# A change to a kernel

A Trainium2 kernel in Tile. Each change is traced through the code before it is run; then its result is given, and at the end why.

## The inputs

From the reference program:

~~~python
D_MODEL = 1024
BATCH = 1
SEQ = 1024
DEPTH = 1
CHUNK = 64
LEFT_CHUNKS = 8
BAND = (LEFT_CHUNKS + 1) * CHUNK
ATT_HEADS = 8
ATT_HEAD_DIM = 64
ATT_WIDTH = ATT_HEADS * ATT_HEAD_DIM
MAX_REL_DIST = 128
SGU_CHUNK = 128
SGU_GROUPS = 4
SGU_WIDTH = 512
SGU_GROUP_DIM = SGU_WIDTH // SGU_GROUPS
N_BRANCHES = 2
IN_WIDTH = 3 * ATT_WIDTH + 2 * SGU_WIDTH + N_BRANCHES * D_MODEL
D_FF = -(-(8 * D_MODEL) // (3 * 256)) * 256
EPS = 1e-6
kernel_name = "hybrid_chunk_attn_sgu_block"
_first_inputs = setup_inputs
_narrow_inputs = setup_inputs
~~~

The reference program's inputs, by name, type and shape:

~~~text
x: float32 [1, 1024, 1024]
norm_mix: float32 [1, 1024]
w_in: float32 [1, 1024, 4608]
att_rel_bias: float32 [1, 8, 257]
sgu_norm_gain: float32 [1, 512]
sgu_norm_bias: float32 [1, 512]
sgu_w: float32 [1, 4, 128, 128]
sgu_b: float32 [1, 4, 128]
w_br_att: float32 [1, 512, 1024]
w_br_sgu: float32 [1, 512, 1024]
b_gate: float32 [1, 2, 1024]
w_out: float32 [1, 1024, 1024]
norm_ffn: float32 [1, 1024]
w_ffn_in: float32 [1, 1024, 5632]
w_ffn_out: float32 [1, 2816, 1024]
norm_final: float32 [1024]
~~~

## The kernel

This version passes the check below. Parts that the changes do not touch are left out, as marked.

~~~python
from contextlib import ExitStack
from itertools import chain
import numpy as np
import concourse.bass as bass
import concourse.tile as tile
from concourse import mybir
from concourse._compat import with_exitstack
from concourse.masks import make_identity
F32 = mybir.dt.float32
F32R = mybir.dt.float32r
AF = mybir.ActivationFunctionType
OP = mybir.AluOpType
P = 128
D = 1024
S = 1024
KB = D // P
HALF = 512
NT = S // P
HEADS = 8
DH = 64
PAIRS = HEADS // 2
BANDT = 5
GROUPS = 4
DFF = 2816
FB = DFF // P
PARTS = 3
LAST = FB - 6 * PARTS
TAKE_F = (0, 2, 1, 2, 0, 2, 3, 2, 2, 4, 2, 1)
TAKE_G = (0, 2, 1, 1, 1, 3, 2, 2, 2, 2, 2, 1, 1, 1, 1, 1, 1, 2, 1, 1, 2, 0, 3)
EARLY = (0, 0, 0, 2, 2, 0, 0)
POOL_LO = (0, 2, 6)
SUMS = (0, 0, 1, 2, 2, 2, 0, 1, 3, 3, 1, 0, 1, 0, 0, 0, 0, 0, 0, 0)
LAZY = (0, 0, 1, 1, 1, 1, 1, 1, 1, 1, 1, 1, 1, 1, 1, 1, 1, 1, 1, 1)
TAKE = (2, 2, 1, 1, 1, 1, 1, 1, 1, 1, 1, 1, 1, 1, 1, 1, 1, 1, 1, 1)
LOW_G = ((0, 1, 1, 1, 0, 1, 0, 1, 1, 1, 0, 1, 0, 1, 1, 1, 0, 1, 0, 1, 1), (1, 0, 0, 0, 0, 1, 1, 0, 1, 0, 0, 1, 0, 0, 1, 0, 1, 1, 0, 0, 1))
SHARES = (((4, 5), (4, 4)), ((4, 3), (4, 4)), ((4, 3), (6, 4)), ((4, 4), (3, 3)))
WAKE = 18
SUM_AT, SPREAD_AT = 12, 8
EPS = 1e-6
NEG = -1e30
GELU_A = 0.044715
GELU_C = 0.7978845608028654
@with_exitstack
def encoder_block(ctx: ExitStack, tc: tile.TileContext, xT, w_in, w_v, w_vs, w_att, w_sgu, w_out,
                  w_ffn_in, w_ffn_out, rel, sgu_wT, sgu_rows, sgu_b, vecs, out):
    nc = tc.nc
    PSUM = bass.MemoryType.PSUM
    const = ctx.enter_context(tc.tile_pool(name="const", bufs=1))
    slots = ctx.enter_context(tc.tile_pool(name="slots", bufs=36))
    wpool = ctx.enter_context(tc.tile_pool(name="wpool", bufs=2))
    tmps = ctx.enter_context(tc.tile_pool(name="tmps", bufs=4))
    small = ctx.enter_context(tc.tile_pool(name="small", bufs=4))
    dram = ctx.enter_context(tc.tile_pool(name="dram", bufs=1, space=bass.MemoryType.DRAM))
    mixer = ctx.enter_context(ExitStack())
    more = mixer.enter_context(tc.tile_pool(name="more", bufs=4))
    ps_d = ctx.enter_context(tc.tile_pool(name="ps_d", bufs=2, space=PSUM))
    banks = ctx.enter_context(ExitStack())
    ps_w = banks.enter_context(tc.tile_pool(name="ps_w", bufs=1, space=PSUM))
    ctx.enter_context(tc.manual_schedule())
    def slot(name, shape=(P, S), dt=F32, pool=slots):
        return pool.tile(list(shape), dt, name=name, tag="slot")
    def tmp(name):
        return tmps.tile([P, HALF], F32, name=name, tag="tmp")
    halves = (slice(0, HALF), slice(HALF, S))
    psum = {"wide": ps_w, "dense": [(ps_d, "dense", 2)], "n": 0}
    def dense_ps(name):
        pools = psum["dense"]
        psum["n"] += 1
        pool, tag, bufs = pools[psum["n"] % len(pools)]
        return pool.tile([P, HALF], F32, name=name, tag=tag, bufs=bufs)
    def wide_ps(name, tag, shape=(P, S)):
        if psum["wide"] is None:
            return dense_ps(name)
        return psum["wide"].tile(list(shape), F32, name=name, tag=tag, bufs=1 + (tag == "v"))
    units = []
    def block(name, src, cols, keep=None, lo_engine=None):
        units.append(dict(name=name, src=src, cols=cols, keep=keep, lo_engine=lo_engine))
        return units[-1]
    state = {"dma": 0, "split": 0, "current": None, "due": None}
    def two_slots(name, pool=slots):
        return [slot(f"{name}_{part}", dt=F32R, pool=pool) for part in ("hi", "lo")]
    def hi_lo_slot(name):
        t = slot(name, (P, 2, HALF), F32R)
        return t[:, 0], t[:, 1]
    def weight_parts(name, pool=wpool):
        return [pool.tile([P, D], F32R, name=f"{name}_{part}", tag=part) for part in ("hi", "lo")]
    def dma_to(n):
        while state["dma"] < min(n, len(units)):
            u = units[state["dma"]]
            u["raw"] = wpool.tile([P, u["cols"]], F32, name=u["name"] + "_raw", tag="raw")
            nc.sync.dma_start(u["raw"], u["src"])
            state["dma"] += 1
    def split_unit(step):
        u = units[state["split"]]
        dma_to(state["split"] + 1)
        u["hi"], u["lo"] = (u["keep"] or weight_parts)(u["name"])
        u["hi"], u["lo"] = u["hi"][:, :u["cols"]], u["lo"][:, :u["cols"]]
        for a in range(0, u["cols"], step):
            hi, lo, raw = (u[part][:, a:min(a + step, u["cols"])] for part in ("hi", "lo", "raw"))
            nc.scalar.copy(hi, raw)
            yield 1
            (u["lo_engine"] or nc.gpsimd).tensor_tensor(out=lo, in0=raw, in1=hi.bitcast(F32), op=OP.subtract)
            yield 1
        state["split"] += 1
        state["current"] = None
    def split_to(n):
        while state["split"] < min(n, len(units)):
            drain(state["current"] or split_unit(D))
    def split_some():
        if state["current"] is None and state["split"] < min(state["due"], len(units)):
            state["current"] = split_unit(HALF)
        if state["current"] is not None:
            next(state["current"], 0)
    def split_soon(n):
        if state["due"] is None:
            split_to(n)
        else:
            state["due"] = n
    def begin(u):
        n = units.index(u)
        split_to(n + 1)
        dma_to(n + 3)
        split_soon(n + 2)
    def split(dst, src, lo_engine=None):
        hi, lo = dst
        nc.scalar.copy(hi, src)
        (lo_engine or nc.gpsimd).tensor_tensor(out=lo, in0=src, in1=hi.bitcast(F32), op=OP.subtract)
    def passes(u, k, rhs):
        hi, lo = rhs
        wh, wl = u["hi"][:, k * P:(k + 1) * P], u["lo"][:, k * P:(k + 1) * P]
        return ((wh, hi), (wh, lo), (wl, hi))
    def half_unit(u, rhs, s, ps):
        kc = len(rhs)
        for k in range(kc):
            for i, (w, x) in enumerate(passes(u, k, rhs[k])):
                nc.tensor.matmul(ps, w, x[:, s], start=k == 0 and i == 0, stop=k == kc - 1 and i == 2)
                yield
    def put_low(low):
        engine, lo, src, hi = low.pop(0)
        engine.tensor_tensor(out=lo, in0=src, in1=hi, op=OP.subtract)
    def multiply(ps, weights, blocks, first):
        wh, wl = weights
        last = len(blocks) - 1
        for k, (hi, lo) in enumerate(blocks):
            ws = slice(k * P, (k + 1) * P)
            for n, (w, x) in enumerate(((wh, hi), (wh, lo), (wl, hi))):
                nc.tensor.matmul(ps, w[:, ws], x, start=first and k == 0 and n == 0, stop=k == last and n == 2,
                                 skip_group_check=True)
    pending = []
    def late_ops(keep, n=None):
        while len(pending) > keep and n != 0:
            if next(pending[0], 0) == 0:
                pending.pop(0)
            elif n is not None:
                n -= 1
    def dense(u, rhs, evac):
        begin(u)
        for half in range(2):
            ps = dense_ps(f"{u['name']}_{half}")
            s = slice(half * HALF, (half + 1) * HALF)
            late_ops(1)
            yield from half_unit(u, rhs, s, ps)
            if half:
                split_soon(units.index(u) + 3)
            ops = evac(half, s, ps)
            if ops is not None:
                pending.append(ops)
    def take(gen, n):
        for _ in range(n):
            if next(gen, 0) == 0:
                return
    def drain(*gens):
        for g in gens:
            for _ in g:
                pass
    qw, kw, uw = {}, {}, {}
    for j in range(PAIRS):
        qw[j] = block(f"wq{j}", w_in[j], D)
        kw[j] = block(f"wk{j}", w_in[4 + j], D)
        if j == 0:
            vw = [block(f"wv{i}", w_v[i], D, keep=two_slots, lo_engine=nc.vector if i >= 2 else None) for i in range(4)]
        for g in {1: (0,), 2: (1,), 3: (2, 3)}.get(j, ()):
            uw[g] = block(f"wu{g}", w_in[8 + g], D)
    gw, bw = [], {}
    for b, wb in enumerate((w_att, w_sgu)):
        for j in range(KB):
            if b == 0 and j < 2:
                gw.append(block(f"wg{j}", w_in[12 + KB * j], D))
            bw[b, j] = block(f"wb{b}_{j}", wb[j], HALF)
            if b == 0 and j == 1:
                vsw = [block(f"wvs{i}", w_vs[i], D, keep=lambda n, i=i: two_slots(n, late if i < 3 else slots)) for i in range(4)]
    vec = const.tile([P, 40], F32, name="vec")
    nc.sync.dma_start(vec, vecs)
    g_mix, g_ffn, g_fin, b_gate = vec[:, 0:8], vec[:, 8:16], vec[:, 16:24], vec[:, 24:40]
    ident = const.tile([P, P], F32, name="ident")
    make_identity(nc, ident)
    ones = const.tile([P, 1], F32, name="ones")
    nc.gpsimd.memset(ones, 1.0)
    minus_half = const.tile([P, NT], F32, name="minus_half")
    nc.gpsimd.memset(minus_half, -0.5)
    def inverse_rms(name, ss, n):
        a = small.tile([P, n], F32, name=name + "_a", tag="rms_a")
        y = small.tile([P, n], F32, name=name + "_y", tag="rms_y")
        t = small.tile([P, n], F32, name=name + "_t", tag="rms_t")
        nc.vector.tensor_scalar(a, ss, 1.0 / D, EPS, op0=OP.mult, op1=OP.add)
        return newton(y, a, t)
    def newton(y, a, t):
        nc.gpsimd.tensor_tensor(out=y, in0=a, in1=minus_half[:, :a.shape[1]], op=OP.pow)
        nc.vector.scalar_tensor_tensor(t, y, -0.5, y, op0=OP.mult, op1=OP.mult)
        nc.vector.tensor_tensor(out=t, in0=t, in1=a, op=OP.mult)
        nc.vector.scalar_tensor_tensor(y, t, 1.5, y, op0=OP.add, op1=OP.mult)
        return y
    def sum_features(name, acc, n, tag="v"):
        ps = wide_ps(name, tag, (P, HALF if tag == "v" else S))
        for i in range(n):
            nc.tensor.matmul(ps[:, i:i + 1], acc[:, i * P:(i + 1) * P], ones, start=True, stop=True)
        return ps[:, :n]
    def spread(cols, ps, n):
        for i in range(n):
            nc.tensor.transpose(ps[:, i * P:(i + 1) * P], cols[:, i:i + 1].to_broadcast([P, P]), ident)
    xg = []
    acc = slot("acc")
    def load_x(k, parts=1):
        x.append(slot(f"x{k}"))
        xg.append((slot(f"xh{k}", dt=F32R), slot(f"xl{k}", dt=F32R)))
        for s in halves if parts == 2 else (slice(0, S),):
            nc.sync.dma_start(x[k][:, s], xT[k * P:(k + 1) * P, s])
            yield 1
            hi, lo = (part[:, s] for part in xg[k])
            nc.scalar.activation(hi, x[k][:, s], AF.Copy, scale=g_mix[:, k:k + 1])
            nc.vector.scalar_tensor_tensor(lo, x[k][:, s], g_mix[:, k:k + 1], hi.bitcast(F32),
                                           op0=OP.mult, op1=OP.subtract)
    def square_x(k):
        q = acc if k == 0 else slot(f"xq{k}")
        if k in POOL_SQUARES:
            nc.gpsimd.tensor_tensor(out=q, in0=x[k], in1=x[k], op=OP.mult)
        else:
            nc.scalar.activation(q, x[k], AF.Square)
        if k:
            nc.vector.tensor_tensor(out=acc, in0=acc, in1=q, op=OP.add)
    def load_first(c0, c1):
        s = slice(c0 * P, c1 * P)
        for u in (qw[0], kw[0]):
            if c0 == 0:
                for part in ("raw", "hi", "lo"):
                    u[part] = wpool.tile([P, D], F32 if part == "raw" else F32R, name=u["name"] + part, tag=part)
            nc.sync.dma_start(u["raw"][:, s], u["src"][:, s])
        yield 1
        for u in (qw[0], kw[0]):
            hi, lo, raw = (u[part][:, s] for part in ("hi", "lo", "raw"))
            nc.scalar.copy(hi, raw)
            nc.gpsimd.tensor_tensor(out=lo, in0=raw, in1=hi.bitcast(F32), op=OP.subtract)
    awake = wide_ps("awake", "s")[:, :P]
    warm = small.tile([P, 1], F32, name="warm", tag="warm", bufs=1)
    nc.scalar.activation(warm, ones, AF.Square)
    POOL_SQUARES = (2, 3)
    x = []
    first_x, first_w = load_x(0, 2), load_first(0, 2)
    next(first_x)
    next(first_w)
    next(first_x)
    drain(first_w, first_x, load_x(1), load_first(2, 4))
    for k in range(2, KB):
        drain(load_x(k))
        square_x(k - 2)
        if k == 2:
            drain(load_first(4, KB))
            state["dma"] = state["split"] = 2
        if k >= 6:
            split_to(k - 3)
    square_x(KB - 2)
    square_x(KB - 1)
    dma_to(6)
    split_to(6)
    for _ in range(WAKE):
        nc.tensor.transpose(awake, ident, ident)
    first = [dense_ps("q0a"), dense_ps("q0b"), *(wide_ps(f"k0{n}", "v", (P, HALF)) for n in "ab")]
    for k in range(KB):
        of_k = [(i, half, n) for i in range(2) for n in range(3) for half in range(2)]
        for i, half, n in of_k if k else sorted(of_k, key=lambda x: x[1]):
            w, b = passes((qw, kw)[i][0], k, xg[k])[n]
            nc.tensor.matmul(first[2 * i + half], w, b[:, halves[half]], start=k == 0 and n == 0,
                             stop=k == KB - 1 and n == 2)
    def project(ps, pieces, t):
        for k in range(KB):
            u, i = pieces[k // 2], k % 2
            wh, wl = (u[part][:, i * HALF:(i + 1) * HALF] for part in ("hi", "lo"))
            hi, lo = (x[:, t * P:(t + 1) * P] for x in xg[k])
            for n, (a, b) in enumerate(((hi, wh), (hi, wl), (lo, wh))):
                nc.tensor.matmul(ps, a, b, start=k == 0 and n == 0, stop=k == KB - 1 and n == 2)
                yield
    dma_to(6)
    split_to(6)
    v = [slot(f"v{i}", (P, HEADS, 2, DH), F32R) for i in range(NT)]
    rstd = slot("rstd")
    rstd_tok = const.tile([P, NT], F32, name="rstd_tok")
    def head_operands(j):
        return {n: slot(f"{n}{j}", dt=F32R) for n in ("qa", "qb", "ka", "kb")}
    def head_evac(o, a, b, scale=None):
        def evac(half, s, ps):
            t = tmp("qkt")
            if scale is None:
                nc.vector.tensor_tensor(out=t, in0=ps, in1=rstd[:, s], op=OP.mult)
            else:
                nc.vector.scalar_tensor_tensor(t, ps, scale, rstd[:, s], op0=OP.mult, op1=OP.mult)
            yield 1
            nc.scalar.copy(o[a][:DH, s], t[:DH])
            yield 1
            nc.scalar.copy(o[b][DH:, s], t[DH:])
            yield 1
            nc.gpsimd.tensor_tensor(out=o[a][DH:, s], in0=t[:DH], in1=o[a][:DH, s].bitcast(F32), op=OP.subtract)
            nc.gpsimd.tensor_tensor(out=o[b][:DH, s], in0=t[DH:], in1=o[b][DH:, s].bitcast(F32), op=OP.subtract)
        return evac
    def q_evac(o):
        return head_evac(o, "qa", "qb", DH ** -0.5)
    def k_evac(o):
        return head_evac(o, "ka", "kb")
    turned = {}
    def turn_queries(j, n):
        t = turned[j, n] = slot(f"turned{j}_{n}", (P, 2, HALF), F32R)
        for i, name in enumerate(("qa", "qb")):
            src = qk[j][name][:, halves[(n + i) % 2]]
            for to, of in ((slice(0, DH), slice(DH, P)), (slice(DH, P), slice(0, DH))):
                nc.gpsimd.tensor_copy(t[to, i], src[of].bitcast(F32))
                yield 1
    qk = {0: head_operands(0)}
    two = wide_ps("v01", "s", (P, 2, HALF))
    for t in range(NT):
        ps = dense_ps(f"v{t}") if t > 1 else two[:, t]
        matmuls = project(ps, vw, t)
        if t == 0:
            take(matmuls, SUM_AT)
            nc.vector.tensor_copy(rstd_tok, inverse_rms("rms1", sum_features("ss1", acc, NT, "t"), NT))
        elif t == 1:
            take(matmuls, SPREAD_AT)
            ps2 = wide_ps("rstd1", "t")
            spread(rstd_tok, ps2, NT)
            nc.scalar.copy(rstd, ps2)
            for evac, tiles in ((q_evac(qk[0]), first[:2]), (k_evac(qk[0]), first[2:])):
                for half in range(2):
                    drain(evac(half, halves[half], tiles[half]))
            drain(turn_queries(0, 0))
        drain(matmuls)
        if t and t % 2 == 0:
            dma_to(6 + t // 2)
            split_to(5 + t // 2)
        for n in {0: (), 1: (0, 1)}.get(t, (t,)):
            hi, lo = (v[n][:, :, part] for part in range(2))
            ps = (two[:, n] if n < 2 else ps).rearrange("p (h d) -> p h d", h=HEADS)
            nc.scalar.activation(hi, ps, AF.Copy, scale=rstd_tok[:, n:n + 1])
            nc.vector.scalar_tensor_tensor(lo, ps, rstd_tok[:, n:n + 1], hi.bitcast(F32),
                                           op0=OP.mult, op1=OP.subtract)
    att = []
    biases = {}
    band = BANDT * P
    def load_bias(h):
        b = apool.tile([P, band], F32, name=f"bias{h}", tag="bias", bufs=3)
        nc.sync.dma_start(b[:, 3 * P:], rel[h])
        biases[h] = b
    def fill_bias(h):
        b = biases[h]
        nc.scalar.copy(b[:, :3 * P], b[:, 3 * P:3 * P + 1].to_broadcast([P, 3 * P]))
        nc.gpsimd.memset(b[DH:, :64], NEG)
        nc.gpsimd.memset(b[:DH, band - 64:], NEG)
    steps = [(2 * j + n, (t + 4 * n) % NT) for j in range(PAIRS) for t in range(NT) for n in range(2)]
    live = {}
    def scores(i):
        h, t = steps[i]
        nb = min(t + 1, BANDT)
        w = nb * P
        k0 = (t + 1) * P - w
        o = qk[h // 2]
        q, k = ((o["qa"], o["ka"]), (o["qb"], o["kb"]))[h % 2]
        other = turned[h // 2, i % (2 * NT) // NT][:, h % 2]
        parts = 2 if nb == BANDT else 1
        c = w // parts
        ps = wide_ps(f"s{i}", "s", (P, 2, HALF))
        qs = slice(t * P, (t + 1) * P)
        for a in range(parts):
            ks = slice(k0 + a * c, k0 + (a + 1) * c)
            nc.tensor.matmul(ps[:, a, :c], q[:, qs], k[:, ks], start=True, stop=False)
            nc.tensor.matmul(ps[:, a, :c], other[:, t % 4 * P:(t % 4 + 1) * P], k[:, ks], start=False, stop=True)
        p = apool.tile([P, band], F32, name=f"p{i}", tag="p")
        low, tot, inv = (small.tile([P, 1], F32, name=f"{n}{i}", tag=n) for n in ("low", "tot", "inv"))
        bias = biases[h][:, band - w:]
        nc.vector.tensor_tensor_reduce(
            out=p[:, :w].rearrange("p (a c) -> p a c", a=parts), in0=ps[:, :parts, :c],
            in1=bias.rearrange("p (a c) -> p a c", a=parts), scale=-1.0, scalar=3e38,
            op0=OP.add, op1=OP.min, accum_out=low)
        live[i] = dict(p=p[:, :w], low=low, tot=tot, inv=inv, nb=nb)
    def exponents(i):
        e = live[i]
        nc.scalar.activation(e["p"], e["p"], AF.Exp, bias=e["low"], scale=-1.0, accum_out=e["tot"])
        nc.vector.reciprocal(e["inv"], e["tot"])
        nc.vector.tensor_scalar(e["p"], e["p"], e["inv"], None, op0=OP.mult)
    pairs = {}
    def turn(i):
# ... lines 398 to 403 left out
        if t % 2 == 0:
            pairs[h] = apool.tile([P, 2, band], F32R, name=f"pth{i}", tag="pth")
        hi = pairs[h][:, t % 2]
        lo = apool.tile([P, band], F32R, name=f"ptl{i}", tag="ptl")
        nc.scalar.copy(hi[:, :w], ps[:, :w])
        nc.vector.tensor_tensor(out=lo[:, :w], in0=ps[:, :w], in1=hi[:, :w].bitcast(F32), op=OP.subtract)
        e["pt"] = (pairs[h], lo)
    outs = {}
    def values(i):
        h, t = steps[i]
        e = live.pop(i)
        hi, lo = e["pt"]
# ... lines 416 to 419 left out
        for b in range(e["nb"]):
            kt = t - e["nb"] + 1 + b
            bs = slice(b * P, (b + 1) * P)
            both = c == 0 and b == 0
            w = v[kt][:, h].rearrange("p a d -> p (a d)") if both else v[kt][:, h, 0]
            nc.tensor.matmul(ps[:P if both else DH, c * P:(c + 1) * P], w, lo[:, bs], start=both, stop=False,
# ... lines 426 to 429 left out
        for kt in range(first[0], t + 1):
            w = v[kt][:, h].rearrange("p a d -> p (a d)")
            b0, b1 = ((kt - f) * P for f in first)
            if kt < first[1]:
                out, x = ps[:, :P], hi[:, 0, b0:b0 + P]
            elif kt == t:
                out, x = ps[:, P:], hi[:, 1, b1:b1 + P]
            else:
# ... lines 438 to 444 left out
    def put_values(i):
        h, t = steps[i]
        if t % 2 == 0:
            return
        ps = outs.pop(h)
        r = slice((h % 2) * DH, (h % 2) * DH + DH)
        dst = att[h // 2][r, (t - 1) * P:(t + 1) * P]
        low = apool.tile([P, 2 * P], F32, name=f"low{i}", tag="low", bufs=1)[:DH]
        nc.scalar.copy(low, ps[DH:])
        nc.vector.tensor_tensor(out=dst, in0=ps[:DH], in1=low, op=OP.add)
    def project_pair(j):
        qk[j] = head_operands(j)
        yield from dense(qw[j], xg, q_evac(qk[j]))
        yield from dense(kw[j], xg, k_evac(qk[j]))
    def gelu_ops(x):
        a = tmp("gelu")
        def cubic():
            nc.scalar.activation(a, x, AF.Square)
            yield 1
            nc.vector.tensor_scalar(a, a, GELU_A, 1.0, op0=OP.mult, op1=OP.add)
            yield 1
            nc.gpsimd.tensor_tensor(out=a, in0=a, in1=x, op=OP.mult)
            yield 1
            yield 1
        def rest(dst):
            nc.scalar.activation(a, a, AF.Tanh, scale=GELU_C)
            yield 1
            nc.vector.scalar_tensor_tensor(dst, a, 1.0, x, op0=OP.add, op1=OP.mult)
            yield 1
        return cubic, rest
    gu = []
    def project_u(g):
        def evac(half, s, ps):
            if half == 0:
                gu.append(slot(f"gu{g}", pool=more if g < 2 else slots))
            x = tmp("ux")
            nc.vector.tensor_tensor(out=x, in0=ps, in1=rstd[:, s], op=OP.mult)
            yield 1
            cubic, rest = gelu_ops(x)
            yield from cubic()
            yield from rest(gu[g][:, s])
        yield from dense(uw[g], xg, evac)
    early = {}
    def early_gate(b):
        def evac(half, s, ps):
            if half == 0:
                early[b] = slot(f"early{b}", pool=more if b else slots)
            nc.vector.tensor_tensor(out=early[b][:, s], in0=ps, in1=rstd[:, s], op=OP.mult)
            if b:
                gate_of_first(b, s)
        return evac
    def gate_of_first(b, s):
        gate = early[b][:, s]
        nc.scalar.activation(gate, gate, AF.Sigmoid, bias=b_gate[:, KB * b:KB * b + 1])
    with tc.tile_pool(name="apool", bufs=2) as apool:
# ... lines 500 to 502 left out
        filler = chain(project_pair(1), project_u(0), project_pair(2), project_u(1), project_pair(3),
                       project_u(2), project_u(3), dense(gw[0], xg, early_gate(0)))
        state["due"] = 0
        turning = turn_queries(0, 1)
        for i in range(len(steps) + 2):
            if i % (2 * NT) == 0 and i < len(steps):
                j = i // (2 * NT)
                if j == PAIRS - 1:
# ... lines 511 to 513 left out
            if i < len(steps):
                if i % (2 * NT) == 4 and j + 1 < PAIRS:
                    load_bias(2 * j + 2)
                scores(i)
                if i % (2 * NT) == 2 * NT - 2 and j + 1 < PAIRS:
                    load_bias(2 * j + 3)
            if i >= 3:
# ... lines 521 to 527 left out
            late_ops(0, 1 + (j == PAIRS - 1))
            if i % (2 * NT) in (6, 2 * NT - 1) and j + 1 < PAIRS:
                fill_bias(2 * j + 2 + i % 2)
            take(filler, share[1])
            if i % (2 * NT) == NT + 1 and j + 1 < PAIRS:
                turning = turn_queries(j + 1, 0)
            elif i and i % (2 * NT) == 0 and i < len(steps):
                turning = turn_queries(j, 1)
            take(turning, 1)
# ... lines 537 to 539 left out
        put_values(len(steps) - 1)
        attT = [two_slots(f"attT{j}") for j in range(PAIRS)]
        for s in halves:
            for j in range(PAIRS):
                split([x[:, s] for x in attT[j]], att[j][:, s], nc.gpsimd if j == 2 and s is halves[0] else nc.vector)
            drain(filler)
            late_ops(0)
            state["due"] = None
            if s is halves[0]:
                split_to(units.index(bw[0, 0]) + 2)
    late = mixer.enter_context(tc.tile_pool(name="late", bufs=6))
    psum.update(dense=[(ps_d, "dense", 2)] * 2 + [(ps_w, "v", 2)] * 2, n=-1)
    vh = []
    rows = slot("rows", (P, 2, HALF))
    nc.sync.dma_start(rows, sgu_rows.partition_broadcast(P))
    mix = slot("mix", (P, 2, GROUPS, P), pool=more)
    nc.sync.dma_start(mix[:, 0], sgu_wT)
    nc.sync.dma_start(mix[:, 1], sgu_b.partition_broadcast(P))
    def gate_values():
        for g in range(GROUPS):
            nc.gpsimd.affine_select(out=mix[:, 0, g], in_=mix[:, 0, g], pattern=[[1, P]], compare_op=OP.is_ge,
                                    fill=0.0, base=0, channel_multiplier=-1)
        split_to(units.index(vsw[-1]) + 1)
        vh.extend(slot(f"vs{i}", (P, 2, HALF)) for i in range(NT // 2))
        agg = small.tile([P, NT, 2], F32, name="agg", tag="agg", bufs=1)
        scale = small.tile([P, NT], F32, name="lnr", tag="lnr", bufs=1)
        rest = {}
        def gelu_end(t):
            y = vh[t // 2][:, t % 2]
            drain(rest.pop(t)(y))
            stats = small.tile([P, 6], F32, name=f"stats{t}", tag="stats")
            nc.vector.bn_stats(stats, y)
            nc.vector.bn_aggr(agg[:, t], stats)
        def deviations(t0, n):
            a, s = (small.tile([P, n], F32, name=f"ln{x}{t0}", tag=f"ln{x}") for x in "as")
            r = scale[:, t0:t0 + n]
            nc.vector.tensor_scalar(a, agg[:, t0:t0 + n, 1], 0.25, EPS, op0=OP.mult, op1=OP.add)
            newton(r, a, s)
            nc.vector.tensor_scalar(r, r, 0.5, None, op0=OP.mult)
        def normalize(t):
            y = vh[t // 2][:, t % 2]
            nc.vector.scalar_tensor_tensor(y, y, agg[:, t, 0:1], rows[:, 0], op0=OP.subtract, op1=OP.mult)
            nc.vector.scalar_tensor_tensor(y, y, scale[:, t:t + 1], rows[:, 1], op0=OP.mult, op1=OP.add)
        for t in range(NT):
            ps = dense_ps(f"vs{t}")
            drain(project(ps, vsw, t))
            x = tmp("vsx")
            nc.scalar.activation(x, ps, AF.Copy, scale=rstd_tok[:, t:t + 1])
            cubic, rest[t] = gelu_ops(x)
            drain(cubic())
            if t:
                gelu_end(t - 1)
# ... lines 592 to 595 left out
            if 2 < t < 5:
                after = units.index(vsw[-1]) + 1
                dma_to(after + t - 1)
                split_to(after + t - 2)
        normalize(5)
        yield 1
# ... lines 602 to 609 left out
    def mix_positions(g):
        pair = sgu[g] = two_slots(f"sgu{g}")
        mp = wide_ps(f"mix{g}", "st"[g % 2], (P, NT, P))
        for t in range(NT):
            nc.tensor.matmul(mp[:, t], vh[t // 2][:, t % 2, g * P:(g + 1) * P], mix[:, 0, g], start=True, stop=True)
        for half in range(2):
            s = slice(half * HALF, (half + 1) * HALF)
            m = tmp("mixed")
            nc.vector.tensor_tensor(out=m.rearrange("p (n t) -> p n t", n=4), in0=mp[:, 4 * half:4 * half + 4],
                                    in1=mix[:, 1, g][:, None, :].to_broadcast([P, 4, P]), op=OP.add)
            nc.vector.scalar_tensor_tensor(m, m, 0.5, gu[g][:, s], op0=OP.mult, op1=OP.mult)
            split([d[:, s] for d in pair], m)
    branch = {(b, half): [] for b in range(2) for half in range(2)}
    def of_branch(b, half, j):
        return branch[b, half][j // 2][:, j % 2]
    first_half = [None] * KB
    def split_merged(js):
        for j in js:
            if first_half[j - j % 2] is None:
                tiles = [slot(f"merged{part}{j}", (P, 2, HALF), F32R) for part in ("hi", "lo")]
                for n in range(2):
                    first_half[j - j % 2 + n] = [t[:, n] for t in tiles]
            nc.scalar.copy(first_half[j][0], of_branch(0, 0, j))
        yield 1
        for j in js:
            hi, lo = first_half[j]
            nc.vector.tensor_tensor(out=lo, in0=of_branch(0, 0, j), in1=hi.bitcast(F32), op=OP.subtract)
    def branch_evac(b, j):
        def evac(half, s, ps):
            if j % 2 == 0:
                branch[b, half].append(slot(f"br{b}_{half}_{j}", (P, 2, HALF)))
            dst = of_branch(b, half, j)
            if j:
                nc.scalar.copy(dst, ps)
            else:
                nc.vector.tensor_tensor(out=dst, in0=ps, in1=early[b][:, s], op=OP.mult)
                if b:
                    sum_ = of_branch(0, half, 0)
                    nc.gpsimd.tensor_tensor(out=sum_, in0=sum_, in1=dst, op=OP.add)
        return evac
    right_m, xn, low_m = {}, [], []
    def at(k, half):
        return xn[k][half] if k == KB - 1 else xn[k][:, halves[half]]
    def put_m(name, k, src, tiles, n, engine=nc.vector):
        hi, lo = (t[:, n] for t in tiles)
        right_m.setdefault(name, []).append((hi, lo))
        nc.scalar.copy(hi, src)
        low_m.append((engine, lo, src, hi.bitcast(F32)))
        if len(low_m) > 1:
            put_low(low_m)
    def minus(dst, a, b):
        nc.vector.tensor_tensor(out=dst, in0=a, in1=b, op=OP.subtract)
    def gate_operands():
        raw, tiles = [], None
        for k in range(KB):
            raw.append(slot(f"xn{k}", pool=late if k < 6 else more))
            nc.sync.dma_start(raw[k], xT[k * P:(k + 1) * P, :])
        def norm(k, s):
            last = k == KB - 1
            dst = tmp("xn7")[:, :] if last and s == halves[1] else raw[k][:, s]
            nc.vector.scalar_tensor_tensor(dst, raw[k][:, s], g_mix[:, k:k + 1], rstd[:, s], op0=OP.mult, op1=OP.mult)
            return dst
        xn.append(norm(0, slice(0, S)))
        yield 1
        for k in range(KB):
            if k + 2 < KB:
                xn.append(norm(k + 1, slice(0, S)))
                yield 1
            elif k + 2 == KB:
                xn.append([norm(k + 1, s) for s in halves])
                yield 1
            name = "b11" if k < 4 else "b21"
            if k % 2 == 0:
                tiles = [slot(f"{name}{x}{k}", (P, 2, HALF), F32R) for x in "hl"]
            put_m(name, k, at(k, 0), tiles, k % 2, nc.gpsimd if k % 2 else nc.vector)
            yield 1
        for k in range(4):
            if k % 2 == 0:
                tiles = [slot(f"t1{x}{k}", (P, 2, HALF), F32R) for x in "hl"]
            minus(at(k, 0), at(k, 1), at(k, 0))
            put_m("t1", k, at(k, 0), tiles, k % 2, nc.gpsimd if k % 2 else nc.vector)
            yield 1
        put_low(low_m)
# ... lines 693 to 704 left out
    def other_operands_m():
        tiles = []
        for k in range(4):
            tiles.append([slot(f"t23{x}{k}", (P, 2, HALF), F32R, pool=more if k == 0 and x == "h" else slots) for x in "hl"])
            put_m("t2", k, at(k, 0), tiles[k], 0)
            yield 1
# ... lines 711 to 719 left out
        put_low(low_m)
    for half, s in enumerate(halves):
        gate_of_first(0, s)
    ending = iter(())
    for j in range(KB):
        if j == 1:
            for n, _ in enumerate(dense(gw[1], xg, early_gate(1))):
                if n % 12 == 11:
                    split_to(units.index(vsw[n // 12]) + 1)
        for n, _ in enumerate(dense(bw[0, j], attT, branch_evac(0, j))):
            if n % 4 == 3:
                next(ending, 0)
        if j == 1:
            ending = gate_values()
            next(ending)
        for g in {4: (0,), 5: (1,), 6: (2, 3)}.get(j, ()):
            mix_positions(g)
# ... lines 737 to 739 left out
    ps_f = ctx.enter_context(tc.tile_pool(name="ps_f", bufs=6, space=PSUM))
    psum.update(wide=None, dense=[(ps_f, "dense", 6)] * 6 + [(ps_d, "dense", 2)] * 2, n=-1)
    order_m = [(p[0], int(p[1])) for p in "11 12 21 61 51 71 22 41 31 62 13 52 72 23 42 32 63 53 73 33 43".split()]
    order_m += [(p, j) for j in range(4, KB) for p in "1625734"]
    moving = {"1": "b11", "2": "b21", "3": "b22", "4": "t4", "5": "t1", "6": "t2", "7": "t3"}
    bank_of = {"1": ("c1", True), "2": ("c1", False), "5": ("c3", True), "3": ("c3", False),
               "6": ("c2", True), "7": ("c2", False), "4": ("c2", False)}
    raws_m, parts_m, state_m = {}, {}, {"next": 0}
    live_m = {j: {} for j in range(1, KB)}
    def load_gate(b, j, half=None):
        if j < KB:
            src = w_in[12 + KB * b + j]
            if b:
                raws_m[b, j, half] = places[:, half]
                nc.sync.dma_start(raws_m[b, j, half], src[:, halves[half]])
            else:
                t = wpool.tile([P, D], F32, name=f"wg{b}_{j}", tag="raw")
                nc.sync.dma_start(t, src)
                raws_m[b, j, 0], raws_m[b, j, 1] = (t[:, s] for s in halves)
    def prepare_m(n):
        while state_m["next"] < min(n, len(order_m)):
            i = state_m["next"]
            p, j = order_m[i]
            if i % 2 == 0:
                parts_m[i // 2] = weight_parts(f"wm{i}")
            a11, a12, a21, a22 = (raws_m.get((b, j, half)) for b in range(2) for half in range(2))
            def combine(dst, op, x, y):
                nc.vector.tensor_tensor(out=dst, in0=x, in1=y, op=op)
                return dst
            if p == "6":
                live_m[j]["s3"] = combine(late.tile([P, HALF], F32, name=f"s3_{j}", tag="s3", bufs=1), OP.subtract, a11, a21)
                combine(a21, OP.add, a21, a22)
                src = combine(a11, OP.subtract, a21, a11)
            elif p == "3":
                src = combine(a12, OP.subtract, a12, a11)
            else:
                src = {"1": a11, "2": a12, "4": a22, "5": a21, "7": live_m.get(j, {}).get("s3")}[p]
            c = slice(i % 2 * HALF, (i % 2 + 1) * HALF)
            split([x[:, c] for x in parts_m[i // 2]], src, nc.vector if p in "67" else None)
            if p == "3":
                load_gate(0, j + 2)
            elif p in "54":
                load_gate(1, j + 1, int(p == "4"))
            state_m["next"] += 1
    def product_m(i):
        p, j = order_m[i]
        e = live_m[j]
        name, first = (f"p{p}", True) if p in "12" else bank_of[p]
        if first:
            e[name] = dense_ps(f"m{name}_{j}")
        multiply(e[name], [x[:, i % 2 * HALF:(i % 2 + 1) * HALF] for x in parts_m[i // 2]], right_m[moving[p]], first)
    def collect_m(i):
        p, j = order_m[i]
        e = live_m[j]
        def gate(b, x, src):
            nc.scalar.activation(x, src, AF.Sigmoid, bias=b_gate[:, KB * b + j:KB * b + j + 1])
        def op(engine, out, x, y, op):
            engine.tensor_tensor(out=out, in0=x, in1=y, op=op)
        vector, pool = nc.vector, nc.gpsimd if j < KB - 1 else nc.vector
        def whole():
            js = {2: (0, 1), 3: (2, 3), 5: (4, 5), 6: (6,), 7: (7,)}.get(j, ())
            if js:
                yield 1
                yield from split_merged(js)
                for n in js:
                    yield 1
                    dst = of_branch(0, int(n > 3), n % 4)
                    pool.tensor_tensor(out=dst, in0=of_branch(0, 1, n), in1=dst, op=OP.subtract)
        if p == "1":
            e["s"] = of_branch(1, j - 1, 0) if j < 3 else late.tile([P, HALF], F32, name=f"p1_{j}", tag="p1", bufs=1)
# ... lines 810 to 862 left out
    def load_w(j):
        pool = wpool if j in (0, 2) else fpool if j in (4, 6) else None
        raws_w[j] = slot(f"wo{j}") if pool is None else pool.tile([P, D], F32, name=f"wo{j}", tag="raw")
        nc.sync.dma_start(raws_w[j], w_out[j])
    def combine_w(r):
        (a11, a12), (a21, a22) = ([raws_w[2 * r + row][:, s] for s in halves] for row in range(2))
        kept_w[r] = slot(f"wo_s{r}", (P, 2, HALF))
        s1, s4 = (kept_w[r][:, n] for n in range(2))
        minus_w[r] = combine(f"wo_s3_{r}", OP.subtract, a11, a21)
        yield 1
        nc.vector.tensor_tensor(out=s1, in0=a21, in1=a22, op=OP.add)
        yield 1
        minus(a11, s1, a11)
        yield 1
        minus(s4, a12, a11)
        yield 1
# ... lines 879 to 894 left out
    def operands_w():
        low, tiles = [], {}
        def put_w(name, k, src):
            if k % 2 == 0:
                tiles[name] = [slot(f"{name}w{x}{k}", (P, 2, HALF), F32R) for x in "hl"]
            hi, lo = (t[:, k % 2] for t in tiles[name])
            right_w.setdefault(name, []).append((hi, lo))
            nc.scalar.copy(hi, src)
            low.append((nc.gpsimd if k == 2 and name != "t2" else nc.vector, lo, src, hi.bitcast(F32)))
            if len(low) > 1:
                put_low(low)
        def m(half, k):
            return of_branch(0, half, k)
        for k in range(4):
            t2 = late.tile([P, HALF], F32, name=f"t2_{k}", tag="s3", bufs=1) if k == 0 else tmp(f"t2_{k}")
# ... lines 910 to 914 left out
        for name, half, k0 in (("t3", 1, 0), ("t4", 0, 4), ("t1", 0, 0), ("b22", 1, 4)):
# ... lines 916 to 943 left out
    fpool = ffn.enter_context(tc.tile_pool(name="fpool", bufs=2))
    def ftmp(name):
        return fpool.tile([P, HALF], F32, name=name, tag="ftmp", bufs=6)
    h = []
    h_dram = dram.tile([KB, P, S], F32, name="h_dram")
    act_dram = dram.tile([FB, P, S], F32, name="act_dram")
    def add_squares(acc, x, first, engine):
        if first:
            nc.scalar.activation(acc, x, AF.Square)
            return
        q = tmp("sq")[:, :x.shape[1]]
        nc.scalar.activation(q, x, AF.Square)
        engine.tensor_tensor(out=acc, in0=acc, in1=q, op=OP.add)
    def residual(j):
        if j < KB:
            h.append(slot(f"h{j}"))
            nc.sync.dma_start(h[j], xT[j * P:(j + 1) * P, :])
    def operand(name):
        return [[slot(f"{name}{part}{i}", (P, 2, HALF), F32R) for i in range(2)] for part in "hl"]
    def put(name, k, src, lo_engine):
        split([x[k // 2][:, k % 2] for x in right[name]], src, lo_engine)
    right = {}
    exact = [slot(f"exact{i}", (P, 2, HALF)) for i in range(KB // 2)]
    def normed(k, s, bc, dst):
        nc.vector.scalar_tensor_tensor(dst, h[k][:, s], g_ffn[:, k:k + 1], bc, op0=OP.mult, op1=OP.mult)
    AHEAD = 4
# ... lines 970 to 978 left out
    raws, sums, parts, state_f = {}, {}, {}, {"next": 0}
    def load_raw(f, i):
        name = f"f{'gu'[i]}{f}"
        pool = (fpool, wpool)[i if f < 2 else 1 - f % 2]
        t = slot(name) if 2 <= f < AHEAD else pool.tile([P, D], F32, name=name, tag="raw")
        nc.sync.dma_start(t, w_ffn_in[i * FB + f])
        raws.setdefault(f, []).append(t)
    def load_pair(f):
        if f < FB:
            load_raw(f, 0)
            load_raw(f, 1)
    def combine(name, op, x, y):
        t = fpool.tile([P, HALF], F32, name=name, tag="sum", bufs=3)
        nc.vector.tensor_tensor(out=t, in0=x, in1=y, op=op)
        return t
# ... lines 994 to 1017 left out
    acc = [ftmp("acc0"), ftmp("acc1")]
    right_w.update(b11=first_half[:4], b21=first_half[4:])
    lazy = []
    def finish_row(j, half, first=False, last=False):
# ... lines 1022 to 1034 left out
    def do_lazy(n):
        for _ in range(min(n, len(lazy))):
            lazy.pop(0)()
    def add_to(j, half, x, engine=nc.vector):
        dst = h[j][:, halves[half]]
        engine.tensor_tensor(out=dst, in0=dst, in1=x, op=OP.add)
# ... lines 1041 to 1071 left out
    def first_operands(k):
        if k % 4 == 0:
            right[("b11", "b21")[k // 4]] = operand(("b11", "b21")[k // 4])
        blk = exact[k // 2][:, k % 2]
        normed(k, halves[0], bc, blk)
        put(("b11", "b21")[k // 4], k % 4, blk, nc.gpsimd if k in POOL_LO else nc.vector)
    AHEAD_W = [3] * 14 + [5] * 14
    combining = chain(*(combine_w(r) for r in range(4)))
    STAGE = order_w.index(("5", 0))
# ... lines 1081 to 1113 left out
    live = {}
    def product(i):
        p, f = order[i]
        e = live.setdefault(f, {})
        name, first = bank_of[p]
        if first:
            e[name] = dense_ps(f"{name}_{f}")
        multiply(e[name], [x[:, i % 2 * HALF:(i % 2 + 1) * HALF] for x in parts[i // 2]],
                 [[x[k // 2][:, k % 2] for x in right[moving[p]]] for k in range(4)], first)
        if i % 2:
            del parts[i // 2]
    def store_act(f, half, x):
        nc.sync.dma_start(act_dram[f][:, halves[half]], x)
# ... lines 1127 to 1160 left out
    def at(tiles, k):
        return tiles[k // 2][:, k % 2]
    def fill(tiles, name):
        tiles.extend(slot(f"{name}{i}", (P, 2, HALF)) for i in range(2))
    def other_operands(bc):
        low = []
        def put_later(name, k, src):
            hi, lo = (x[k // 2][:, k % 2] for x in right[name])
            nc.scalar.copy(hi, src)
            low.append((nc.vector if k % 2 else nc.gpsimd, lo, src, hi.bitcast(F32)))
            if len(low) > 1:
                put_low(low)
# ... lines 1173 to 1191 left out
        for name, tiles, x, y in (("t3", b12, b22, b12), ("t4", exact[2:], exact[2:], t12)):
# ... lines 1193 to 1219 left out
    def stage_act(f):
        staged[f] = slot(f"stage{f}")
        nc.sync.dma_start(staged[f], act_dram[f])
# ... lines 1223 to 1247 left out
    def load_rows(n):
        c, r = n // 4, n % 4
        if c < PARTS:
            rows_g[c, r] = []
            for j in (2 * r, 2 * r + 1):
                t = slot(f"fo{c}_{j}") if r % 2 or n == 2 else wpool.tile([P, D], F32, name=f"fo{c}_{j}", tag="raw")
                nc.sync.dma_start(t[:, :2 * W3], w_ffn_out[j][:, c * 2 * W3:(c + 1) * 2 * W3])
                rows_g[c, r].append(t)
    def prepare_g(n):
        while state_g["next"] < min(n, len(order_g)):
# ... lines 1258 to 1261 left out
            def combine(name, op, x, y):
                t = tmp(f"{name}_{i}")[:, :W3]
                nc.vector.tensor_tensor(out=t, in0=x, in1=y, op=op)
                return t
# ... lines 1266 to 1274 left out
            t = wpool.tile([P, D], F32R, name=f"g{i}", tag=("hi", "lo")[i % 2])
# ... lines 1276 to 1281 left out
    def product_g(i):
        c, r, p = order_g[i]
        name, first = bank_of[p]
        if first:
            banks_g[name, r] = dense_ps(f"{name}_{c}_{r}")
        multiply(banks_g[name, r], parts_g.pop(i), right_g[c, moving[p]], first)
# ... lines 1288 to 1292 left out
        name, row, half = {"1": ("c1", None, None), "2": ("c1", 0, 0), "5": ("c3", 1, 1), "3": ("c3", 0, 1),
                           "6": ("c2", 0, 1), "7": ("c2", 1, 1), "4": ("c2", 1, 0)}[p]
# ... lines 1295 to 1300 left out
    def split_act(f):
        act[f] = two_slots(f"act{f}")
        split(act[f], staged.pop(f), nc.vector)
# ... lines 1304 to 1325 left out
    gpool = ctx.enter_context(tc.tile_pool(name="gpool", bufs=1))
    h_all = gpool.tile([P, KB, S], F32, name="h_all", tag="h")
    h = [h_all[:, j] for j in range(KB)]
    first_g = gpool.tile([P, 4, HALF], F32, name="first_g", tag="first")
# ... lines 1330 to 1347 left out
        elif n in (12, 15, 18, 21):
# ... lines 1349 to 1353 left out
    acc = slot("acc3")
# ... lines 1355 to 1401 left out
def _blocks(w):
    k, n = w.shape[0] // P, w.shape[1] // P
    return np.ascontiguousarray(w.reshape(k, P, n, P).transpose(2, 1, 0, 3).reshape(n, P, k * P))
def _pieces(w):
    return np.ascontiguousarray(w.reshape(4, 2, P, HALF).transpose(0, 2, 1, 3).reshape(4, P, 2 * HALF))
def kernel(**inputs):
# ... lines 1408 to 1431 left out
    aps = {n[3:]: nc.dram_tensor(n, v.shape, mybir.dt.from_np(v.dtype), kind="ExternalInput").ap()
           for n, v in arrays.items()}
    out = nc.dram_tensor("out", (D, S), F32, kind="ExternalOutput").ap()
# ... lines 1435 to 1439 left out
~~~

## The check

Each version is built for the chip and then run in the instruction-level simulator with its race detector on. The run must end, and the outputs must be finite and agree with the reference within bounds. A version can fail by a data race, a semaphore race, a deadlock, NaN or inf, wrong values, a read of memory that it has not written, or a refusal by the build. The simulator fills memory that was never written with NaN and refuses most reads of bytes that still belong to an earlier tile. Tile gives a tile its slot at its first write; tiles of one tag take their slots in the order in which the code first writes them, while other ready work may be reordered; a deadlock over slots is found when the kernel is built. The race detector takes semaphore waits and drains, with what follows from them, as order. Queue order serves between TensorE's matmuls and transposes, except in the row-tile case below; on another engine it does not order a compute instruction's write after an earlier compute instruction's read, whatever the distance. It also counts as data races, when nothing orders them, two engines on one PSUM bank and 32-partition quadrant, reads included; two matmuls from different row tiles of one tiling mode into one bank and quadrant; and two Pool instructions in which different Q7 cores both read or both write the same 16 partitions, the cores being counted from each operand's start partition. A wait on an engine's compute instruction covers its earlier compute instructions. Most reads of SBUF or PSUM bytes last written under another tensor's name are refused, padding included.

## Change 1, to the kernel above

~~~diff
--- before.py
+++ after.py
@@ -35,7 +35,7 @@
 LOW_G = ((0, 1, 1, 1, 0, 1, 0, 1, 1, 1, 0, 1, 0, 1, 1, 1, 0, 1, 0, 1, 1), (1, 0, 0, 0, 0, 1, 1, 0, 1, 0, 0, 1, 0, 0, 1, 0, 1, 1, 0, 0, 1))
 SHARES = (((4, 5), (4, 4)), ((4, 3), (4, 4)), ((4, 3), (6, 4)), ((4, 4), (3, 3)))
 WAKE = 18
-SUM_AT, SPREAD_AT = 12, 8
+SUM_AT, SPREAD_AT = 6, 12
 EPS = 1e-6
 NEG = -1e30
 GELU_A = 0.044715
@@ -178,7 +178,7 @@
         qw[j] = block(f"wq{j}", w_in[j], D)
         kw[j] = block(f"wk{j}", w_in[4 + j], D)
         if j == 0:
-            vw = [block(f"wv{i}", w_v[i], D, keep=two_slots, lo_engine=nc.vector if i >= 2 else None) for i in range(4)]
+            vw = [block(f"wv{i}", w_v[i], D, keep=two_slots, lo_engine=nc.vector) for i in range(4)]
         for g in {1: (0,), 2: (1,), 3: (2, 3)}.get(j, ()):
             uw[g] = block(f"wu{g}", w_in[8 + g], D)
     gw, bw = [], {}
@@ -219,25 +219,27 @@
         for i in range(n):
             nc.tensor.transpose(ps[:, i * P:(i + 1) * P], cols[:, i:i + 1].to_broadcast([P, P]), ident)
     xg = []
-    acc = slot("acc")
     def load_x(k, parts=1):
         x.append(slot(f"x{k}"))
         xg.append((slot(f"xh{k}", dt=F32R), slot(f"xl{k}", dt=F32R)))
-        for s in halves if parts == 2 else (slice(0, S),):
+        pieces = halves if parts == 2 else (slice(0, S),)
+        for s in pieces:
             nc.sync.dma_start(x[k][:, s], xT[k * P:(k + 1) * P, s])
             yield 1
-            hi, lo = (part[:, s] for part in xg[k])
-            nc.scalar.activation(hi, x[k][:, s], AF.Copy, scale=g_mix[:, k:k + 1])
-            nc.vector.scalar_tensor_tensor(lo, x[k][:, s], g_mix[:, k:k + 1], hi.bitcast(F32),
-                                           op0=OP.mult, op1=OP.subtract)
+            if parts == 2:
+                scale_x(k, s)
+    def scale_x(k, s=slice(0, S)):
+        hi, lo = (part[:, s] for part in xg[k])
+        nc.scalar.activation(hi, x[k][:, s], AF.Copy, scale=g_mix[:, k:k + 1])
+        nc.vector.scalar_tensor_tensor(lo, x[k][:, s], g_mix[:, k:k + 1], hi.bitcast(F32), op0=OP.mult, op1=OP.subtract)
     def square_x(k):
-        q = acc if k == 0 else slot(f"xq{k}")
-        if k in POOL_SQUARES:
-            nc.gpsimd.tensor_tensor(out=q, in0=x[k], in1=x[k], op=OP.mult)
-        else:
-            nc.scalar.activation(q, x[k], AF.Square)
-        if k:
-            nc.vector.tensor_tensor(out=acc, in0=acc, in1=q, op=OP.add)
+        nc.scalar.activation(x[k], x[k], AF.Square)
+    def add_x(k):
+        nc.vector.tensor_tensor(out=x[0], in0=x[0], in1=x[k], op=OP.add)
+    def load_v(i):
+        u = vw[i]
+        u["raw"] = wpool.tile([P, D], F32, name=u["name"] + "_raw", tag="raw") if i < 2 else slot(u["name"] + "_raw")
+        nc.sync.dma_start(u["raw"], u["src"])
     def load_first(c0, c1):
         s = slice(c0 * P, c1 * P)
         for u in (qw[0], kw[0]):
@@ -253,34 +255,56 @@
     awake = wide_ps("awake", "s")[:, :P]
     warm = small.tile([P, 1], F32, name="warm", tag="warm", bufs=1)
     nc.scalar.activation(warm, ones, AF.Square)
-    POOL_SQUARES = (2, 3)
     x = []
     first_x, first_w = load_x(0, 2), load_first(0, 2)
     next(first_x)
     next(first_w)
     next(first_x)
-    drain(first_w, first_x, load_x(1), load_first(2, 4))
-    for k in range(2, KB):
-        drain(load_x(k))
-        square_x(k - 2)
-        if k == 2:
-            drain(load_first(4, KB))
-            state["dma"] = state["split"] = 2
-        if k >= 6:
-            split_to(k - 3)
-    square_x(KB - 2)
-    square_x(KB - 1)
-    dma_to(6)
+    drain(first_w, first_x, load_x(1))
+    more_w = load_first(2, 4)
+    next(more_w)
+    drain(load_x(2))
+    last_w = load_first(4, KB)
+    next(last_w)
+    drain(*(load_x(k) for k in range(3, KB)))
+    scale_x(1)
+    drain(more_w)
+    scale_x(2)
+    square_x(0)
+    drain(last_w)
+    for i in range(4):
+        load_v(i)
+    state["dma"], state["split"] = 6, 2
+    scale_x(3)
+    square_x(1)
+    scale_x(4)
+    scale_x(5)
+    add_x(1)
+    scale_x(6)
+    scale_x(7)
+    split_to(3)
+    square_x(2)
+    split_to(4)
+    square_x(3)
+    add_x(2)
+    split_to(5)
+    square_x(4)
+    add_x(3)
     split_to(6)
+    for k in range(5, KB):
+        square_x(k)
+        add_x(k - 1)
+    add_x(KB - 1)
+    acc = x[0]
     for _ in range(WAKE):
         nc.tensor.transpose(awake, ident, ident)
     first = [dense_ps("q0a"), dense_ps("q0b"), *(wide_ps(f"k0{n}", "v", (P, HALF)) for n in "ab")]
     for k in range(KB):
         of_k = [(i, half, n) for i in range(2) for n in range(3) for half in range(2)]
-        for i, half, n in of_k if k else sorted(of_k, key=lambda x: x[1]):
+        for i, half, n in sorted(of_k, key=lambda x: x[2] == 1 if k else x[1]):
             w, b = passes((qw, kw)[i][0], k, xg[k])[n]
             nc.tensor.matmul(first[2 * i + half], w, b[:, halves[half]], start=k == 0 and n == 0,
-                             stop=k == KB - 1 and n == 2)
+                             stop=k == KB - 1 and n == 1)
     def project(ps, pieces, t):
         for k in range(KB):
             u, i = pieces[k // 2], k % 2
@@ -289,8 +313,6 @@
             for n, (a, b) in enumerate(((hi, wh), (hi, wl), (lo, wh))):
                 nc.tensor.matmul(ps, a, b, start=k == 0 and n == 0, stop=k == KB - 1 and n == 2)
                 yield
-    dma_to(6)
-    split_to(6)
     v = [slot(f"v{i}", (P, HEADS, 2, DH), F32R) for i in range(NT)]
     rstd = slot("rstd")
     rstd_tok = const.tile([P, NT], F32, name="rstd_tok")
@@ -328,10 +350,9 @@
     for t in range(NT):
         ps = dense_ps(f"v{t}") if t > 1 else two[:, t]
         matmuls = project(ps, vw, t)
-        if t == 0:
+        if t == 1:
             take(matmuls, SUM_AT)
             nc.vector.tensor_copy(rstd_tok, inverse_rms("rms1", sum_features("ss1", acc, NT, "t"), NT))
-        elif t == 1:
             take(matmuls, SPREAD_AT)
             ps2 = wide_ps("rstd1", "t")
             spread(rstd_tok, ps2, NT)
~~~

### Trace

1. The diff, hunk by hunk.
 - `SUM_AT, SPREAD_AT = 6, 12`: positions inside a `project` generator.
 - `vw`: all four units now take `lo_engine=nc.vector`.
 - `acc = slot("acc")` goes. `load_x` scales only if `parts == 2`. `scale_x`, an in-place `square_x`, `add_x` and `load_v` are new. The `xq` tiles and `POOL_SQUARES` go.
 - The opening sequence is rewritten: order of loads, splits and squares, `state["dma"], state["split"] = 6, 2`, and `acc = x[0]`.
 - The q0/k0 matmuls get a new sort for k > 0, with `stop` at `n == 1`.
 - The second `dma_to(6)`/`split_to(6)` pair goes.
 - The row sum moves from t == 0 to t == 1, ahead of the spread (PSUM tag "t").

2. Generators by hand. `next(first_x)` appends x[0] and xg[0], starts the DMA of columns 0:512 and yields. `next(first_w)` creates raw/hi/lo for wq0 and wk0 and starts columns 0:256. The second `next(first_x)` runs `scale_x(0, 0:512)` and starts the DMA of 512:1024. `drain(first_w, first_x, load_x(1))` splits columns 0:256, runs `scale_x(0, 512:1024)` and loads x[1] without scaling. Then `more_w` starts columns 256:512, x[2] loads, `last_w` starts 512:1024, and x[3] to x[7] load. The appends run in the order 0 to 7, so index k matches. `scale_x` is defined below `load_x`, but both names are bound before the first `next`.

3. Is each xh/xl written before the matmuls? `scale_x` is called for 1, 2, 3, 4, 5, 6, 7, each over the default full slice, and k = 0 is done in halves. All 16 tiles are fully written. The weight columns are 0:256, 256:512 (`drain(more_w)`) and 512:1024 (`drain(last_w)`), so wq0 and wk0 hi/lo are complete too.

4. Can an in-place square destroy x[k] before it is scaled? `square_x` writes `x[k]` over itself on ScalarE. Program order: square 0 follows both halves of scale 0; square 1 follows scale 1; squares 2 to 7 follow `scale_x(7)`. The VectorE read of x[k] in `scale_x`, for lo, is on another engine, so a write-after-read wait is needed; Tile tracks it, since both name the same tile. Input and output of the activation are one identical pattern, with no partial overlap. Closed.

5. Is the sum complete? The adds into x[0]: `add_x(1)` after squares 0 and 1; `add_x(2)` after square 2; `add_x(3)` after square 3; the loop k = 5, 6, 7 gives add 4, 5, 6; the last is `add_x(KB - 1)`. That is each of 1 to 7 once, after its own square, in the order 1 to 7. `acc = x[0]` is [128, 1024] F32, as `sum_features` needs with `acc[:, i * P:(i + 1) * P]`. A later user of the unsquared x would get squares; the printed later readers, `gate_operands` and `residual`, fetch `xT` again by DMA. The partly left-out functions are not guessed at.

6. The raw tiles of vw. wpool tag "raw" has 2 buffers, held by wq0 and wk0. `load_v(0)` and `load_v(1)` first write after `drain(last_w)`, where the last readers of those raws stand, so the SP queue waits only on ScalarE and GpSimd work already issued. wv2 and wv3 raw are `slot(...)` tiles of [128, 1024] F32, and `u["raw"][:, a:...]` covers them. Units 0 and 1 are wq0 and wk0, and 2 to 5 are wv0 to wv3, so 6 and 2 are the right counters. `split_to(3)` reaches `dma_to(3)`, where 6 < 3 is false, so no raw is replaced. `split_to(4)`, (5) and (6) finish wv1 to wv3. The removed second pair would have done nothing.

7. Slots, tag "slot", 36. Opening: 8 x + 16 xh/xl = 24; + 2 raws = 26; + 8 wv hi/lo = 34. All fit without any release. Later, at t = 6: 16 xg + 8 wv + rstd + 4 operands + 1 turned + 7 v = 37, one above 36. Is that a new cycle? v6 must wait for a release. `project` at t = 7 last reads wv0 at k = 1, which frees two slots. Its bank in the two-buffer "dense" tag was v5's, and v5 was the 36th tile, already placed and read out. So t = 7 can run while v6 waits, and no cycle closes. The x tiles and raws are dead by then, just as acc and xq were, so the total there is unchanged.

8. Matmul groups. For k = 0 the sort is by half, so each bank sees n = 0, 1, 2, with start at n = 0. For k = 3 the key `x[2] == 1` puts n = 0 and 2 of q and k first, then n = 1; per bank that is 0, 2, 1. For k = 7 each bank's last is n = 1, and `stop=k == KB - 1 and n == 1` fits. No bank gets a second start. The products per bank remain 24. The Trainium skill says that only the first matmul of a group clears the written bits over its bank; the four groups sit in four separate banks.

9. The move to t == 1. At t = 0 the 24 matmuls of two[:, 0] run through and nothing reads `rstd_tok`, since `{0: ()}` is empty. At t = 1: 6 matmuls, eight column sums into the "t" tile, then 12 more (18 in all), then `ps2` in the same one-buffer tag, then the rest. Does `ps2` block? It waits for ss1's one reader, the `tensor_scalar` in `inverse_rms`, which depends only on the sums. The transposes wait for `rstd_tok`, made on VectorE and GpSimd, and neither waits there on a later matmul. No cycle.

10. Could sums or transposes clear the open group of two[:, 1]? "v01" is a tag "s" tile of two banks, while ss1 and rstd1 lie in tag "t". Live tiles never share a bank, so the start flags there leave the v1 partial sum alone. `rstd` is written before both evacuations of `first` and `rstd_tok` before v0 and v1 read it.

11. New operands: `lo_engine=nc.vector` writes F32R in SBUF from two SBUF inputs starting at partition 0, so the different-quadrant hang rule does not apply. `add_x` has the same starts. GpSimd loses its squares and gains nothing; no PSUM operand is added to it.

12. Weighing: no fault follows from any step. The riskiest new access is the in-place `nc.scalar.activation(x[k], x[k], AF.Square)`; it is closed by every `scale_x(k)` preceding it in the code, on one tracked tile. Next is the slot pressure, 34 of 36 in the opening. The forecast is a pass; what doubt remains lies in the left-out lines.

Verdict before the run: it passes the check (chance of passing: 90 in 100).

### Result

The version passed the check.

## Why change 1 passed

A near version deadlocked:

~~~text
DeadlockException: Deadlock detected!
Tile wv0_raw_130 (needed by I-131, InstDMACopy from kernel.py::242) is waiting for a slot of tag 'raw' of pool 'wpool' (bufs=2); all of that tag's slots are held by wk0raw_105, wq0raw_101.
If the tiles on a line above must be live at the same time, raise bufs= for their tag or give some of them another tag.
  line 1454, in kernel: with tile.TileContext(nc) as tc:
~~~

From that version to this one:

~~~diff
--- before.py
+++ after.py
@@ -267,6 +267,5 @@
     last_w = load_first(4, KB)
     next(last_w)
-    drain(*(load_x(k) for k in range(3, KB)), *(load_v(i) or () for i in range(4)))
-    state["dma"], state["split"] = 6, 2
+    drain(*(load_x(k) for k in range(3, KB)))
     scale_x(1)
     drain(more_w)
@@ -274,4 +273,7 @@
     square_x(0)
     drain(last_w)
+    for i in range(4):
+        load_v(i)
+    state["dma"], state["split"] = 6, 2
     scale_x(3)
     square_x(1)
~~~

The place most easily broken is where `load_v` stands. `wv0_raw` and `wv1_raw` take tag `raw` of `wpool`, whose two slots `wq0` and `wk0` hold until the last copy and subtract of their columns. Here `for i in range(4): load_v(i)` follows `drain(last_w)`, so those readers come earlier in the code and need nothing behind the waiting DMA.

The near version called `load_v` while building the arguments of `drain(*(load_x(k) ...), *(load_v(i) or () ...))`. That runs before `load_x(3)` starts and before `drain(more_w)` and `drain(last_w)`. The message names the result: `wv0_raw_130` waits for a slot held by `wk0raw_105` and `wq0raw_101`.

The message does not print the rest of the cycle; it is likely this. The DMAs of `wv2_raw`, `wv3_raw` and x3 to x7 stand behind `wv0_raw` on the SP queue. They are first writes of tag `slot`, ahead in code order of `xh1` and `xl1`. `scale_x(1)` writes those two, so it must wait, and on ScalarE it stands before the copies that would release `raw`. The rule, stated with the check, is that tiles of one tag are first written in code order. In the passing version x3 to x7 are issued first, so `scale_x(1)` can run.

On a chip. No chip run of this version is shown, and a pass in the simulator leaves that open.

The trace in hindsight. Step 6 decided it: `load_v(0)` and `load_v(1)` come "after `drain(last_w)`, where the last readers of those raws stand". That is exactly what the near version lacks. It did not mention the first-write order of tag `slot`, which likely closes the near version's cycle through `scale_x(1)`.

The recounts hold: 34 slots in the opening, 37 wanted at v6, 24 products per bank, 6 + 12 = 18 matmuls before the spread. 

The pass settles the doubt in step 7, that v6 can wait while the matmuls of t = 7 run, and those in steps 4 and 9 for the simulator. Step 5 set aside the partly left-out readers of x rather than guess.

To carry over. When loads into a small tag are moved earlier, check that the last readers of the tiles holding its slots come before the load in the code. Check also that no such reader stands behind the first write of another tag's tile whose turn comes after a DMA queued behind that load, counting calls made while arguments are evaluated.
